# A change to a kernel

A Trainium2 kernel in raw Bass. Each change is traced through the code before it is run; then its result is given, and at the end why.

## The inputs

From the reference program:

~~~python
D_MODEL = 1024
BATCH = 1
SEQ = 512
DEPTH = 2
NSA_HEADS = 8
NSA_KV_HEADS = 2
NSA_GROUP = NSA_HEADS // NSA_KV_HEADS
HEAD_DIM = 64
ROPE_DIMS = HEAD_DIM // 4
ROPE_THETA = 500000.0
CMP_BLOCK = 32
CMP_STRIDE = 16
CMP_HIDDEN = 2 * HEAD_DIM
SLC_BLOCK = 64
SLC_TOPK = 16
WINDOW = 512
Q_BLOCK = 128
SLC_Q_CHUNK = 32
NSA_WIDTH = NSA_HEADS * HEAD_DIM
KV_WIDTH = NSA_KV_HEADS * HEAD_DIM
S5_WIDTH = 256
S5_GROUP_CH = 16
S5_GROUPS = S5_WIDTH // S5_GROUP_CH
S5_STATE = 64
N_BRANCHES = 2
N_EXPERT_GROUPS = 4
EXPERTS_PER_GROUP = 8
N_EXPERTS = N_EXPERT_GROUPS * EXPERTS_PER_GROUP
EXPERT_TOP_K = 2
EXPERT_FF = 512
MOE_BLOCK = 128
RMS_EPS = 1e-6
NEG_BIG = -1e30
IN_COLS = NSA_WIDTH + 6 * KV_WIDTH + 3 * NSA_HEADS + S5_WIDTH + N_BRANCHES * D_MODEL
kernel_name = 'hybrid_nsa_s5_hiermoe_trunk'
~~~

The reference program's inputs, by name, type and shape:

~~~text
x: float32 [1, 512, 1024]
positions: int32 [1, 512]
norm_mix: float32 [2, 1024]
norm_ffn: float32 [2, 1024]
w_in: float32 [2, 1024, 3608]
q_gain: float32 [2, 64]
k_gain: float32 [2, 64]
cmp_k_pos: float32 [2, 32, 64]
cmp_k_w1: float32 [2, 2048, 128]
cmp_k_w2: float32 [2, 128, 64]
cmp_v_pos: float32 [2, 32, 64]
cmp_v_w1: float32 [2, 2048, 128]
cmp_v_w2: float32 [2, 128, 64]
s5_a_re: float32 [2, 16, 64]
s5_a_im: float32 [2, 16, 64]
s5_log_dt: float32 [2, 16]
s5_b_re: float32 [2, 16, 64, 16]
s5_b_im: float32 [2, 16, 64, 16]
s5_c_re: float32 [2, 16, 16, 64]
s5_c_im: float32 [2, 16, 16, 64]
s5_d: float32 [2, 256]
s5_glu: float32 [2, 256, 512]
proj_nsa: float32 [2, 512, 1024]
proj_s5: float32 [2, 256, 1024]
w_out: float32 [2, 1024, 1024]
router_group: float32 [2, 1024, 4]
router_group_bias: float32 [2, 4]
router_expert: float32 [2, 1024, 32]
router_expert_bias: float32 [2, 32]
expert_gate: float32 [2, 32, 1024, 512]
expert_up: float32 [2, 32, 1024, 512]
expert_down: float32 [2, 32, 512, 1024]
~~~

## The kernel

This version passes the check below. Parts that the changes do not touch are left out, as marked.

~~~python
from contextlib import ExitStack
import itertools
import numpy as np
import concourse.bass as bass
from concourse import mybir
F32 = mybir.dt.float32
I32 = mybir.dt.int32
BF16 = mybir.dt.bfloat16
ALU = mybir.AluOpType
ACT = mybir.ActivationFunctionType
AX = mybir.AxisListType
P = 128
D = 1024
S = 512
NT = S // P
# ... lines 16 to 18 left out
KVH = 2
GRP = HEADS // KVH
DH = 64
HALF = 8
NCMP = 31
# ... lines 24 to 39 left out
SCALE = DH ** -0.5
# ... lines 41 to 59 left out
GROUPS = TOKS[0] + TOKS[1] + [("u", 0), ("u", 1)] + TOKS[2] + [("kc", 0), ("vc", 0)] + TOKS[3]
GROUPS += [x for t in range(NT) for x in (("tq", t), ("tk", t))]
GROUPS += [("hid", 0), ("hid", 1), ("cmp", 0), ("cmp", 1), ("tkc", 0)]
GIDX = {g: i for i, g in enumerate(GROUPS)}
# ... lines 64 to 71 left out
CMPB, SLC, WIN = range(3)
UNITS = [(qt, gp, br) for qt in range(NT) for gp in range(GRP // 2) for br in range(3)]
FILL_AT = [5, 4, 3, 2]
NEAR = [(t, half) for t in range(4) for half in range(2)]
NEAR_BANK = [4, 0, 6, 2]
def fill_steps():
    at = itertools.accumulate(x for u in UNITS for x in (FILL_AT[u[0]] - 1, 1))
    at = list(at)
    ends = [sum(FLEN[:i + 1]) - FILL_AHEAD for i in range(len(FILL))]
    return [next((n for n, d in enumerate(at) if d >= e), len(at)) for e in ends]
FILL_STEP = fill_steps()
GATE_S5_AT = FILL_STEP[FIDX[("z", 3)]] // 2 + 1
def fills_ending(step):
    return [i for i in range(FILLED, len(FILL)) if FILL_STEP[i] == step]
# ... lines 86 to 91 stand in the diff
    return sum((key_tiles(u) + 1 - kt % 2) // 2 for u in UNITS[:n]) + kt // 2 + 1
def trunk(nc, a, out):
    with ExitStack() as ctx:
        def sb(name, shape, dt=F32):
            return ctx.enter_context(nc.sbuf_tensor(name, shape, dt))
        sems = {"mix": [], "exp": []}
        def sem(name, part="mix"):
            s = ctx.enter_context(nc.semaphore(name))
            if part:
                sems[part].append(s)
            return s
        x = sb("x", [P, NT, D])
        h = sb("h", [P, NT, D])
        hT = sb("hT", [P, KD, S])
        raw = h
# ... lines 107 to 111 left out
        def view(at_kb, *shape):
            n = int(np.prod(shape))
            v = arena[:, int(at_kb * KB):int(at_kb * KB) + n]
            names = "abcd"[:len(shape)]
            if len(shape) == 1:
                return v
            return v.rearrange(f"p ({' '.join(names)}) -> p {' '.join(names)}", **dict(zip(names, shape)))
# ... lines 119 to 147 left out
        qT = view(64, GRP, S)
        kT = view(72, 2, S)
        w_last = view(64, KD, CW + 24)
        k2 = view(76, 2, KVH + 1, S // 2)
        w1 = view(82, 2, 16, P)
        prob = view(76, 2, GRP, S)
        pT = view(92, 4, S)
        oT = view(100, GRP, S)
        lb = view(100, 2, NST, S5L, CH)
        qn = [view(126 + 2 * t, 512) for t in range(2)] + [view(100 + 2 * t, 512) for t in range(2)]
        s5x = view(100, 2, NST, S5J)
        s5in = view(32, 2, NST, P)
# ... lines 160 to 166 stand in the diff
        sT = view(110, 2, S)
        rot_c, rot_s = (view(114 + 4 * i, NST, S5J) for i in range(2))
        zval, zsig = (view(114 + 4 * i, 2, S) for i in range(2))
        gT = view(122, 2, S)
        sq = view(122, D)
        spare = spare_slot
        w_glu = spare[:, D:2 * D].rearrange("p (k n) -> p k n", k=2)
        bbt = spare[:, 2 * D:2 * D + 512].rearrange("p (i t c) -> p i t c", i=4, t=NST)
        sbm = spare[:, 2 * D + 512:2 * D + 768].rearrange("p (i t c) -> p i t c", i=2, t=NST)
        toep = spare[:, 0:D].rearrange("p (t i c) -> p t i c", t=NST, i=S5L)
        cT = spare[:, 2 * D + 768:2 * D + 1280].rearrange("p (i k n) -> p i k n", i=2, k=2)
        dmat = spare[:, 2 * D + 1280:2 * D + 1536].rearrange("p (t c) -> p t c", t=NST)
# ... lines 179 to 188 left out
        ident = sb("ident", [P, P])
        causal = h[:, 0, 0:P]
        before = h[:, 2, 0:P]
# ... lines 192 to 197 left out
        cmpmask = h[:, 1, 0:NT * (NCMP + 1)].rearrange("p (t c) -> p t c", t=NT)
        ident_h = sb("ident_h", [P, P], BF16)
        causal_h = sb("causal_h", [P, P], BF16)
        half_i = view(125, 2).bitcast(I32)
        cmpmask_h = sb("cmpmask_h", [P, NT, NCMP + 1], BF16)
# ... lines 203 to 214 left out
        q_gain = sb("q_gain", [P, DH])
        k_gain = sb("k_gain", [P, DH])
        cpos = sb("cpos", [P, 2, CSTR])
        w_r = sb("w_r", [P, KD, NR])
        b_r = sb("b_r", [P, NR])
        sa = sb("sa", [P, 3, NST])
        scm = sb("scm", [P, 2, 2, P])
        of_half = sb("of_half", [P, 2])
        sd = sb("sd", [P, NST])
        s5v = sb("s5v", [P, 24, NST])
        pw = sb("pw", [P, 3, NST, S5L + 1])
        turnv = sb("turnv", [P, 2, 8, NST])
        bbw = sb("bbw", [P, 2, NST, 2 * SCH])
# ... lines 228 to 234 stand in the diff
        rs = sb("rs", [P, 12, NT])
        place = sb("place", [P, 9, NT, 2])
        w_far = sb("w_far", [P, NT, 2])
        w_near = sb("w_near", [P, NT, 2])
        table = sb("table", [P, 2, P], I32)
        slot_tok = sb("slot_tok", [P, 1], I32)
        slot_row = sb("slot_row", [P, 1], I32)
        g_route = sb("g_route", [P, KD])
        halves = sb("halves", [P, 2, NT])
        slot_root = halves[:, 0, 0:1]
        MAXR = S // CAP
        x_rows = nc.dram_tensor("x_rows", (S, D + NROOT), F32, kind="Internal").ap()
        y_rows = nc.dram_tensor("y_rows", (2 * S, D), F32, kind="Internal").ap()
        cnt = sb("cnt", [P, 13])
        rounds = sb("rounds", [P, 2], I32)
        bank = ctx.enter_context(nc.psum_tensor("bank", [P, 8, 512], F32))
# ... lines 251 to 275 left out
        pj_done = sem("pj_done")
# ... lines 277 to 286 left out
        chunk_done = sem("chunk_done")
        states_ready = sem("states_ready")
        y_done = sem("y_done")
        gelu_done = sem("gelu_done")
        sT_ready = sem("sT_ready")
        fill_done = sem("fill_done")
        fill_evac = sem("fill_evac")
        gsig_ready = sem("gsig_ready")
        qk_mean = sem("qk_mean")
        qk_root = sem("qk_root")
        qk_ready = sem("qk_ready")
        kcn_ready = sem("kcn_ready")
        ng_copied = sem("ng_copied")
        cpos_zero = sem("cpos_zero")
        cpos_ready = sem("cpos_ready")
        score_done = sem("score_done")
        max_ready = sem("max_ready")
        exp_done = sem("exp_done")
        p_ready = sem("p_ready")
        tr_done = sem("tr_done")
        evac_act = sem("evac_act")
        evac_dve = sem("evac_dve")
        pv_done = sem("pv_done")
        o_evac = sem("o_evac")
        merge_mm = sem("merge_mm")
        merged = sem("merged")
        out_mm = sem("out_mm")
        x_mixed = sem("x_mixed")
        logit_mm = sem("logit_mm")
        w_o_in = [sem(f"w_o_in{i}") for i in range(2)]
# ... lines 317 to 362 left out
        def last_use(c):
            if c < 3:
                return pj_done, GIDX[("tok", c + 2, NT - 1)] + 1
            if c < 5:
                return pj_done, GIDX[[("u", 1), ("vc", 0)][c - 3]] + 1
# ... lines 368 to 398 left out
        def _(pool):
# ... lines 400 to 404 left out
            step(pool.memset(ident[:, :], 0.0))
# ... lines 406 to 412 left out
            step(pool.affine_select(out=ident[:, :], in_=ident[:, :], compare_op=ALU.not_equal, fill=1.0,
# ... lines 414 to 418 left out
            step(pool.affine_select(out=cmpmask[:, :, :], in_=cmpmask[:, :, :], compare_op=ALU.is_ge, fill=BIG,
                                    base=-(CBLK - 1), pattern=[[P, NT], [-CSTR, NCMP + 1]], channel_multiplier=1))
# ... lines 421 to 425 left out
            step(pool.tensor_copy(ident_h[:, :], ident[:, :]))
            step(pool.tensor_copy(causal_h[:, :], causal[:, :]))
            step(pool.tensor_copy(cmpmask_h[:, :, :], cmpmask[:, :, :]))
            step(pool.tensor_copy(before_h[:, :], before[:, :]))
            step(pool.tensor_copy(iota_f[:, :], iota_i))
            step(pool.tensor_copy(row_f[:, :, :], row_i))
            assert n[0] == N_POOL
            pool.sem_inc(mix_clear, 1)
            pool.sem_inc(exp_clear, 1)
            with pool.Fori(0, DEPTH) as l:
                for i in range(2):
                    pool.memset(k2[:, i, KVH, :], 0.0).then_inc(cpos_zero, 1)
                pool.wait_ge(cpos_zero, 2)
                pool.wait_ge(mix_in, N_MIX_IN)
                for i in range(2):
                    pool.tensor_copy(k2[:, i, KVH, 0:CSTR], cpos[:, i, :]).then_inc(cpos_ready, 1)
                def gather(idx):
                    pool.indirect_dma_start(xrow, None, x_rows[:, :], bass.IndirectOffsetOnAxis(ap=idx, axis=0),
                                            bounds_check=S - 1, oob_is_err=False).then_inc(rows_in, 16)
                def scatter(idx):
                    pool.indirect_dma_start(y_rows[:, :], bass.IndirectOffsetOnAxis(ap=idx, axis=0), yslot, None,
                                            bounds_check=2 * S - 1, oob_is_err=False).then_inc(y_out, 16)
                pool.wait_ge(table_ready, 1)
                pool.wait_ge(x_out, 32 * NT)
                gather(table[:, 1, 0:1])
                pool.wait_ge(xg_ready, 4)
                gather(table[:, 1, 1:2])
                wait_reg(pool, left_mix, l * 4 + 4)
                for s in sems["mix"]:
                    pool.sem_clear(s)
                pool.sem_inc(mix_clear, 1)
# ... lines 457 to 483 left out
        def _(sp):
            sp.dma_start(x[:, 0, :], a["x"][0][0:P, :]).then_inc(x_tile[0], 16)
            with sp.Fori(0, DEPTH) as l:
                def small(s, dst, src):
                    sp.dma_start(dst, src, allow_slow_non_contiguous=True).then_inc(s, 16)
                def weights(c):
# ... lines 490 to 493 left out
                    if name == "proj_nsa":
                        src = lay(name, l)[:, col:col + n].rearrange("(j g d) n -> j d g n", j=KVH, g=GRP)
                        for j in range(KVH):
                            for g in range(GRP):
                                sp.dma_start(dst[DH * j:DH * j + DH, g, :], src[j, :, g, :]).then_inc(ring_in[RING_AT[c]], 16)
# ... lines 499 to 512 left out
                for g in range(2):
                    small(s5_in, sa[DH * g:DH * g + DH, 2, :], dts[g:g + 1, :].broadcast_to([DH, NST]))
# ... lines 515 to 523 left out
                for i, c in enumerate("kv"):
# ... lines 525 to 528 left out
                    small(mix_in, w2[:, i, :], lay(f"cmp_{c}_w2", l))
# ... lines 530 to 537 left out
                rows = y_rows.rearrange("(s k) d -> s k d", k=2)
                for k in range(2):
                    sp.dma_start(rows[:, k, :], a["x"][0]).then_inc(y_blank, 16)
# ... lines 541 to 555 left out
                for c in range(2):
                    cols = slice(512 * c, 512 * c + 512)
# ... lines 558 to 604 left out
        def _(pe):
# ... lines 606 to 608 left out
            def turn(t):
                pe.wait_ge(norm["mix", "h"], t + 1)
                for q in range(2):
# ... lines 612 to 614 left out
                    for k in range(4):
                        m = pe.transpose(bank[:, 4 + i % 4, P * k:P * k + P],
                                         h[:, t, P * (4 * q + k):P * (4 * q + k) + P], ident[:, :])
                    m.then_inc(norm["mix", "tr"], 1)
            def mm(dst, pairs, tap=None):
                for i, (w, m) in enumerate(pairs):
                    r = pe.matmul(dst, w, m, start=(i == 0), stop=(i == len(pairs) - 1))
                    if tap is not None and i >= len(pairs) - 4:
                        s5_step(("s5k", tap + i - (len(pairs) - 4)))
                return r
# ... lines 625 to 647 left out
            def group(g, tap=None):
                i = GIDX[g]
# ... lines 650 to 655 left out
                if kind == "u":
                    w = chunk(3)
                    r = mm(b, [(w[:, k, P * g[1]:P * g[1] + P], hT[:, k, :]) for k in range(KD)])
                elif kind in ("kc", "vc"):
                    w = chunk(4)
                    o = P * (kind == "vc")
                    r = mm(b, [(w[:, k, o:o + P], hT[:, k, :]) for k in range(KD)], tap)
                elif kind == "tok" and g[1] == 5:
                    pe.wait_ge(last_in, 16)
                    r = mm(b[:, 0:CW + 24], [(hT[:, k, P * g[2]:P * g[2] + P], w_last[:, k, :]) for k in range(KD)])
                elif kind == "tok":
                    w = chunk(g[1] - 2)
                    r = mm(b[:, 0:CW], [(hT[:, k, P * g[2]:P * g[2] + P], w[:, k, :]) for k in range(KD)], tap)
                elif kind == "hid":
                    pe.wait_ge(mix_in, N_MIX_IN)
                    pe.wait_ge(pj_evac, i)
                    pe.wait_ge(cpos_ready, 2)
                    n = KVH + 1
                    for m in range(CSTR):
                        for c in range(2):
                            r = pe.matmul(bank[:, (i + c) % NBANK, 0:n * NCMP].rearrange("p (h c) -> p h c", h=n),
                                          w1[:, c, m, :], k2[:, c, :, m:m + CSTR // 2 * (NCMP - 1) + 1:CSTR // 2],
                                          start=(m == 0), stop=(m == CSTR - 1))
                            if m == CSTR - 1 and c == 0:
                                r.then_inc(pj_done, 1)
                        if m % 4 < 3:
                            fill(1)
                    r.then_inc(pj_done, 1)
# ... lines 684 to 692 stand in the diff
                    for k in range(GRP):
                        r = pe.transpose(b[:, P * k:P * k + P], qn[t][:, P * k:P * k + P], ident[:, :])
                elif kind == "tk":
                    t = g[1]
                    for k in range(2):
                        o = 512 + 256 * k
                        r = pe.transpose(b[:, P * k:P * k + P], raw[:, t, o:o + P], ident[:, :])
                elif kind == "tkc":
                    pe.wait_ge(kcn_ready, 1)
                    r = pe.transpose(b[:, 0:NCMP], kcn[0:NCMP, :], ident[0:NCMP, 0:NCMP])
                r.then_inc(pj_done, 1)
            def s5_step(g):
                kind = g[0]
                if kind == "s5c":
                    pe.wait_ge(c_placed, 2)
                    for i in range(2):
                        for k in range(2):
                            c = P * (2 * i + k)
                            r = pe.transpose(bank[:, S5B, c:c + P], scm[:, i, k, :], ident[:, :])
                    r.then_inc(s5_tr, 1)
                elif kind == "s5l":
                    pe.wait_ge(lb_ready, 1)
                    pe.wait_ge(s5_mat, 2)
                    for i in range(2):
                        for k in range(2):
                            for j in range(4):
                                r = pe.transpose(bank[:, S5B + 2 * i + k, P * j:P * j + P],
                                                 lb[:, i, 4 * k + j, :, :].rearrange("p a b -> p (a b)"), ident[:, :])
# ... lines 721 to 731 left out
                elif kind == "s5v":
                    pe.wait_ge(s5_mat, 6)
                    pe.wait_ge(taps_ready, 10)
                    pe.wait_ge(pj_evac, GIDX[("u", 1)] + 1)
# ... lines 736 to 742 left out
                else:
                    pe.wait_ge(states_ready, 2)
                    for k, i in [(s // S5L, s % S5L) for s in range(g[1], g[2])]:
                        cols = slice(S5J * i, S5J * i + S5J)
                        for part in range(3):
                            for j in range(4):
                                t = 4 * k + j
                                w = toep[:, t, i, :] if part == 0 else s5out[:, part - 1, t, i, :]
                                m = us5[:, t, :] if part == 0 else s5x[:, part - 1, t, :]
                                r = pe.matmul(bank[CH * j:CH * j + CH, S5B + k, cols], w, m,
                                              start=(part == 0), stop=(part == 2))
                            if i == S5L - 1 and part == 2:
                                r.then_inc(y_done, 1)
                            if part < 2 or i % 2 == 0:
                                fill(1)
# ... lines 758 to 801 stand in the diff
                if n == 0:
                    pe.wait_ge(gelu_done, 2)
                turn_tile(0)
                fill(1)
                for kt in range(1, min(nt, 3)):
                    turn_tile(kt)
                for kt in range(nt):
                    if kt == 2 and nt == 4:
                        turn_tile(3)
                    add_tile(kt)
            def merge():
                ws = chunk(13)
                for m in range(KD):
# ... lines 815 to 818 left out
                    mm(bank[:, 2 * (m % 2) + 1, :], [(ws[:, k, P * m:P * m + P], sT[:, k, :]) for k in range(2)])
                    if m == 0:
                        pe.wait_ge(o_evac, 8)
                    r = mm(bank[:, 2 * (m % 2), :], [(wa[:, k, o:o + P], oT[:, k, :]) for k in range(4)])
# ... lines 823 to 836 left out
            def turn_x(t, c):
# ... lines 838 to 840 left out
                for k in range(4):
                    r = pe.transpose(bank[:, 4 + c, P * k:P * k + P], x[:, t, 512 * c + P * k:512 * c + P * k + P], ident[:, :])
# ... lines 843 to 870 left out
            def keep_at_work(n):
                for i in range(n):
                    pe.matmul(bank[:, 3, :], ident[:, :], x[:, i % NT, 0:512], start=True, stop=True)
# ... lines 874 to 906 left out
            def experts(l):
                def turn_rows():
                    for k in range(KD):
                        r = pe.transpose(bank[:, k // 4, P * (k % 4):P * (k % 4) + P],
                                         xrow[:, k:D:KD], ident[:, :])
# ... lines 912 to 922 left out
                def pair(pp, base, last):
# ... lines 924 to 928 left out
                    def matrix(dst, first, free, second_half=None):
                        if by_halves(first, last):
                            for half in range(2):
                                landed(first + half)
                                both(dst, xg, first, slice(0, FF), KD, half, second_half).then_inc(free, 1)
                        else:
                            landed(first, first + 1)
                            both(dst, xg, first, slice(0, FF), KD, None, second_half).then_inc(free, 2)
# ... lines 937 to 939 left out
                    if last:
                        pe.wait_ge(shares_ready, 1)
                        for t in range(NT):
                            r = pe.transpose(bank[:, 7, P * t:P * t + P], share[:, t, :], ident[:, :])
# ... lines 944 to 948 left out
                    for f in range(KF):
                        r = pe.transpose(bank[:, 6, P * f:P * f + P], hid[:, f:FF:KF], ident[:, :])
                    r.then_inc(at_done, 1)
                    wait_reg(pe, at_ready, it + 1)
                    for rows in range(2) if last else (None,):
                        landed(*((6 * pp + 4, 6 * pp + 5) if rows is None else (6 * pp + 4 + rows,)))
                        for half in range(2):
                            if rows != 1:
                                wait_reg(pe, y_ready, it * 2 + (1 + half))
                            r = both(bank[:, 4 + half, :], actT, 6 * pp + 4, slice(512 * half, 512 * half + 512), KF, rows)
                            if half == 0 and rows != 0:
# ... lines 960 to 987 left out
            for i in range(4):
                pe.matmul(bank[:, 3, :], ident[:, :], bbw.rearrange("p i t c -> p (i t c)"), start=True, stop=True)
# ... lines 990 to 992 left out
            for l in range(DEPTH):
# ... lines 994 to 1019 left out
                for t in range(NT):
                    group(("tq", t))
                    group(("tk", t))
# ... lines 1023 to 1034 left out
                for n in range(len(UNITS)):
                    rest = fill(FILL_AT[UNITS[n][0]] - 1, one_group=True)
                    if n + 1 < len(UNITS):
# ... lines 1038 to 1051 left out
        def _(act):
# ... lines 1053 to 1065 left out
            def ffn_norm(t):
                ffn_square(t, 0)
                for c in range(2 if t < NT - 1 else 1):
# ... lines 1069 to 1071 left out
                    act.activation(xT[:, t % 2, 4 * c:4 * c + 4, :].rearrange("p k t -> p (k t)"), bank[:, 4 + c, :], ACT.Copy)\
# ... lines 1073 to 1080 left out
            def evac(g):
                i = GIDX[g]
                act.wait_ge(pj_done, i + 1)
                b = bank[:, i % NBANK, :]
                kind = g[0]
                if kind == "u":
                    for j in range(4):
                        for i in range(S5L):
                            r = act.activation(us5[CH * (S5L - 1 - i):CH * (S5L - i), 4 * g[1] + j, :],
                                               b[CH * j:CH * j + CH, i:S:S5L], ACT.Copy)
                elif kind in ("kc", "vc"):
                    o = 1 if kind == "vc" else 0
                    for hh in range(KVH):
                        rows = slice(DH * hh, DH * hh + DH)
                        for e in range(2):
                            r = act.activation(k2[DH * e:DH * e + DH, o, hh, :], b[rows, e:S:2], ACT.Copy)
                elif kind == "tok":
                    if g[1] == 5:
                        act.activation(gsig[:, g[2], :], b[:, CW:CW + 24], ACT.Copy).then_inc(ng_copied, 1)
                    r = act.activation(raw[:, g[2], CW * (g[1] - 2):CW * (g[1] - 1)], b[:, 0:CW], ACT.Copy)
                elif kind == "hid":
                    act.activation(hb[:, g[1]:g[1] + 1], b[:, KVH * NCMP:KVH * NCMP + 1], ACT.Copy).then_inc(act_chain, 1)
                    act.wait_ge(act_chain, g[1] + 1)
# ... lines 1104 to 1110 stand in the diff
                elif kind == "tk":
# ... lines 1112 to 1118 stand in the diff
                act.wait_ge(qk_mean, t + 1)
                act.activation(qstat[:, 2, cols], qstat[:, 1, cols], ACT.Sqrt).then_inc(qk_root, 1)
            def evac_fill(i):
                act.wait_ge(fill_done, i + 1)
                kind, m = FILL[i]
                if kind == "gate":
                    r = act.activation(gates[:, m, :], bank[:, FB, :], ACT.Tanh, scale=0.5)
                elif m < 2:
                    r = act.activation(zval[:, m, :], bank[:, FB, :], ACT.Copy, scale=0.5)
                else:
                    r = act.activation(zsig[:, m - 2, :], bank[:, FB, :], ACT.Tanh, scale=0.5)
                r.then_inc(fill_evac, 1)
            def table_of(function, n):
                act.activation(hb[:, 0:1], some[:, :], function).then_inc(act_chain, 1)
                act.wait_ge(act_chain, n)
            def gelus(k):
                act.wait_ge(y_done, k + 1)
                act.activation(gT[:, k, :].rearrange("p (c i) -> p i c", i=S5L),
                               bank[:, S5B + k, :].rearrange("p (i c) -> p i c", i=S5L), ACT.Gelu_apprx_tanh)\
# ... lines 1138 to 1157 stand in the diff
                act.activation(oT[:, 2 * gp:2 * gp + 2, P * qt:P * qt + P],
                               bank[:, 6, 0:2 * P].rearrange("p (g t) -> p g t", g=2), ACT.Copy)\
                   .then_inc(o_evac, 1)
            def load_x(t):
                act.dma_start(x[:, t, :], a["x"][0][P * t:P * t + P, :]).then_inc(x_tile[t], 16)
            load_x(1)
            act.wait_ge(dve_const, N_DVE_CONST)
            act.dma_start(pos_i[:, 0:NT], a["positions"][0].rearrange("(t p) -> p t", p=P),
                          allow_slow_non_contiguous=True).then_inc(x_in, 16)
            act.dma_start(pos_i[0:NCMP, NT:NT + 1],
                          a["positions"][0, CBLK - 1:S].rearrange("(c o) -> c o", o=1)[0:(NCMP - 1) * CSTR + 1:CSTR, :],
                          allow_slow_non_contiguous=True).then_inc(x_in, 16)
            for l in range(DEPTH):
# ... lines 1171 to 1187 left out
                act.activation(s5v[:, 0, :], sa[:, 2, :], ACT.Exp).then_inc(s5_dt, 1)
                act.wait_ge(s5_ang, 1)
                act.activation(s5v[:, 4, :], s5v[:, 1, :], ACT.Exp).then_inc(s5_trig, 1)
# ... lines 1191 to 1204 left out
                act.activation(gsig.rearrange("p t n -> p (t n)"), gsig.rearrange("p t n -> p (t n)"), ACT.Tanh, scale=0.5)\
                   .then_inc(gsig_ready, 1)
                evac_fill(1)
                for t in range(NT):
                    evac(("tq", t))
                    evac(("tk", t))
# ... lines 1211 to 1228 left out
                for n in range(len(UNITS)):
# ... lines 1230 to 1234 left out
                    for i in range(4):
                        if n + 1 < len(UNITS):
                            exp(n + 1, i)
                        if i == 1 and key_tiles(UNITS[n]) > 2:
                            evac_prob(n, 2)
                    if UNITS[n][2] == WIN:
                        evac_heads(n)
                for i in fills_ending(2 * len(UNITS)):
# ... lines 1243 to 1247 left out
                act.activation(rs[:, 8:12, :].rearrange("p g t -> p t g"), lg[:, :, 0:4], ACT.Exp).then_inc(r_exp, 1)
                act.wait_ge(r_exp_in, 2)
                act.activation(rs[:, 7, :], rs[:, 6, :], ACT.Exp).then_inc(r_exp, 1)
# ... lines 1251 to 1255 left out
                with act.Fori(0, nb * PAIRS) as it:
                    wait_reg(act, gate_free, it * 2 + 2)
                    act.activation(hid, bank[:, 2, :], ACT.Silu, scale=slot_root).then_inc(silu_done, 1)
                    wait_reg(act, at_done, it + 1)
                    act.activation(actT.rearrange("p a b -> p (a b)"), bank[:, 6, :], ACT.Copy).then_inc(at_ready, 1)
                    wait_reg(act, half_done, it + 1)
                    wait_reg(act, yslot_free, it + 1)
                    act.activation(yslot[:, 0:512], bank[:, 4, :], ACT.Copy).then_inc(y_ready, 1)
                    wait_reg(act, down_free, it + 1)
                    act.activation(yslot[:, 512:1024], bank[:, 5, :], ACT.Copy).then_inc(y_ready, 1)
                leave(act, left_exp)
        @block.vector
        def _(dve):
            TT, TS, STT = dve.tensor_tensor, dve.tensor_scalar, dve.scalar_tensor_tensor
            def bc(ap, n):
                shape = list(ap.shape)
                return ap.unsqueeze(len(shape)).broadcast_to(shape + [n])
# ... lines 1273 to 1301 left out
            def angles():
# ... lines 1303 to 1307 left out
                link0.do(TT(ang, bc(posf, HALF), mid(invf[:, :], 5), ALU.mult))
                link0.do(dve.tensor_copy(cost[:, :, :], ang))
                reduce_angle(link0, cost[:, :, :], angk, ang, angc, rope_angle)
            def scale_tile(t):
                col = slice(t, t + 1)
# ... lines 1313 to 1317 left out
            def copy_turned(t):
                if t == 0:
                    dve.wait_ge(gain_in, 16)
                for i in range(2 * t, 2 * t + 2):
                    q = i % 2
                    dve.wait_ge(norm["mix", "tr"], i + 1)
                    TT(hT[:, 4 * q:4 * q + 4, P * t:P * t + P], bank[:, 4 + i % 4, :].rearrange("p (k t) -> p k t", k=4),
                       bc(g_mix[:, 4 * q:4 * q + 4], P), ALU.mult).then_inc(norm["mix", "hT"], 1)
            for l in range(DEPTH):
# ... lines 1327 to 1337 left out
                for g in range(2):
                    TS(scm[:, :, :, DH * g:DH * g + DH], c_rows, of_half[:, g:g + 1], None, ALU.mult).then_inc(c_placed, 1)
# ... lines 1340 to 1345 left out
                pr, pi, pn = pw[:, 0], pw[:, 1], pw[:, 2]
                do(TT(pr[:, :, 1], v(MAG), v(CS), ALU.mult))
# ... lines 1348 to 1352 left out
                do(TS(v(T2), pr[:, :, 1], 1.0, None, ALU.subtract))
# ... lines 1354 to 1361 left out
                for i, (f, m) in enumerate(((FRE, 0), (FIM, 1), (FRE, 1), (FIM, 0))):
                    do(TT(bbt[:, i, :, :], bc(v(f), SCH), sbm[:, m, :, :], ALU.mult))
                for i, op in ((0, ALU.subtract), (1, ALU.add)):
                    for g in range(2):
                        rows = slice(DH * g, DH * g + DH)
                        link(TT(bbw[rows, i, :, SCH * g:SCH * g + SCH], bbt[rows, 2 * i, :, :], bbt[rows, 2 * i + 1, :, :], op))
# ... lines 1368 to 1379 left out
                do(TT(v(T0), pr[:, :, 1], pr[:, :, 1], ALU.mult))
                do(TT(v(T1), pi[:, :, 1], pi[:, :, 1], ALU.mult))
                do(TT(pr[:, :, 2], v(T0), v(T1), ALU.subtract))
                do(TT(v(T2), pr[:, :, 1], pi[:, :, 1], ALU.mult))
# ... lines 1384 to 1386 left out
                r, r2 = complex_product(pr[:, :, 3:5], pi[:, :, 3:5], pr[:, :, 1:3], pi[:, :, 1:3],
                                        bc(pr[:, :, 2], 2), bc(pi[:, :, 2], 2), small_tmp)
# ... lines 1389 to 1394 left out
                r, r2 = complex_product(lb[:, 0, :, 1:S5L, :], lb[:, 1, :, 1:S5L, :],
                                        spread(bbw[:, 0], S5L - 1), spread(bbw[:, 1], S5L - 1),
                                        bc(pr[:, :, 1:S5L], CH), bc(pi[:, :, 1:S5L], CH), cut3)
# ... lines 1398 to 1400 left out
                def sums_qk(t):
                    if t < NT:
                        rows, cols, width, src = slice(0, P), slice(16 * t, 16 * t + 16), D, raw[:, t, :]
                        dve.wait_ge(pj_evac, GIDX[("tok", 5, t)] + 1)
                    else:
                        rows, cols, width, src = slice(0, NCMP), slice(64, 66), P, kcraw[0:NCMP, :]
                        dve.wait_ge(pj_evac, GIDX[("cmp", 0)] + 1)
                    do(TT(sq[rows, 0:width], src, src, ALU.mult))
                    do(dve.tensor_reduce(qstat[rows, 0, cols], sq[rows, 0:width].rearrange("p (n d) -> p n d", d=DH),
                                         AX.X, ALU.add))
                    TS(qstat[:, 1, cols], qstat[:, 0, cols], 1.0 / DH, EPS, ALU.mult, ALU.add).then_inc(qk_mean, 1)
                    dve.wait_ge(qk_root, t + 1)
                    do(dve.reciprocal(qstat[:, 0, cols], qstat[:, 2, cols]))
                def turned(x, rows, col, slot):
                    n = int(np.prod(x.shape[1:-1]))
                    x1, x2 = x[..., 0:HALF], x[..., HALF:2 * HALF]
                    tab = [y[rows, col, :] for y in (cost, sint)]
# ... lines 1418 to 1420 left out
                    tmp = [rtmp[rows, i, slot:slot + n, :] for i in range(4)]
# ... lines 1422 to 1424 left out
                def rope(parts, rows, col):
                    parts = [turned(x, rows, col, slot) for x, slot in parts]
# ... lines 1427 to 1434 left out
                def norm_qk(t):
                    r = qstat[:, 0, 16 * t:16 * t + 16]
                    Q = qn[t].rearrange("p (g d) -> p g d", d=DH)
                    K = raw[:, t, 512:1024].rearrange("p (b g d) -> p b g d", b=2, d=DH)[:, :, 0:2, :]
                    rk = r[:, 8:16].rearrange("p (b g) -> p b g", b=2)[:, :, 0:2].unsqueeze(3).broadcast_to([P, 2, 2, DH])
                    for j in range(KVH):
                        link(TT(Q.rearrange("p (g j) d -> p g j d", j=KVH)[:, :, j, :],
                                raw[:, t, 256 * j:256 * j + 256].rearrange("p (g d) -> p g d", d=DH),
                                bc(r[:, GRP * j:GRP * j + GRP], DH), ALU.mult))
                    do(TT(K, K, rk, ALU.mult))
                    link(TT(Q, Q, mid(q_gain[:, :], 8), ALU.mult))
                    do(TT(K, K, k_gain[:, :].unsqueeze(1).unsqueeze(1).broadcast_to([P, 2, 2, DH]), ALU.mult))
                    rope([(Q, 0), (K, 8)], slice(0, P), t)
# ... lines 1448 to 1460 left out
                for i, (x1, x2) in enumerate(((pr, pi), (pn, pr))):
                    link(TT(wide[0], c_re, bc(x1[:, :, 1:5], CH), ALU.mult))
                    do(TT(wide[1], c_im, bc(x2[:, :, 1:5], CH), ALU.mult))
                    do(TT(s5out[:, i], wide[0], wide[1], ALU.add))
                link(dve.memset(toep, 0.0))
                link(TT(dmat[0:CH], ident[0:CH, 0:CH].unsqueeze(1).broadcast_to([CH, NST, CH]), bc(sd[0:CH, :], CH), ALU.mult))
# ... lines 1467 to 1498 left out
                for k in range(7):
                    m = 1 << k
                    tmp = [w[:, :, 0:m] for w in s5w]
                    r, r2 = complex_product(rot_c[:, :, m:2 * m], rot_s[:, :, m:2 * m], rot_c[:, :, 0:m], rot_s[:, :, 0:m],
                                            bc(tc(k), m), bc(ts(k), m), tmp)
# ... lines 1504 to 1529 left out
                    link(dve.memset(s5x[:, :, :, 0:1], 0.0))
                    link(TT(w[0], w[1], rc, ALU.mult))
                    link(TT(w[2], w[3], rs_, ALU.mult))
                    link.sync()
                    n = S5J - 1
                    TT(s5x[:, 0, :, 1:S5J], s5w[0][:, :, 0:n], s5w[2][:, :, 0:n], ALU.subtract).then_inc(states_ready, 1)
                    dve.wait_ge(states_ready, 1)
                    link(TT(w[0], w[3], rc, ALU.mult))
                    do(TT(w[2], w[1], rs_, ALU.mult))
                    TT(s5x[:, 1, :, 1:S5J], s5w[0][:, :, 0:n], s5w[2][:, :, 0:n], ALU.add).then_inc(states_ready, 1)
                dve.wait_ge(pj_done, GIDX[("tk", NT - 1)] + 1)
                chunk_scan()
# ... lines 1542 to 1547 stand in the diff
                dve.wait_ge(gsig_ready, 1)
                do(TS(gsig, gsig, 1.0, 0.5, ALU.add, ALU.mult))
                def gate_s5():
                    dve.wait_ge(fill_evac, FIDX[("z", 3)] + 1)
                    for m in range(2):
# ... lines 1553 to 1566 stand in the diff
                    gv = gsig[:, qt, :].rearrange("p (j g b) -> p g j b", j=KVH, g=GRP)[:, 2 * gp:2 * gp + 2, :, br]
# ... lines 1568 to 1573 stand in the diff
                def evac_prob(n, kt):
                    c = first_tr(n) + kt
                    dve.wait_ge(tr_done, c + 1)
                    if c >= 4:
                        dve.wait_ge(pv_done, c - 3)
                    dve.tensor_copy(pT[:, c % 4, :], bank[:, 5, :]).then_inc(evac_dve, 1)
                for i in range(4):
                    maximum(0, i)
                for n in range(len(UNITS)):
                    weigh(n)
                    for i in range(4):
                        if n + 1 < len(UNITS):
                            maximum(n + 1, i)
                        if i % 2 and key_tiles(UNITS[n]) > i:
# ... lines 1588 to 1609 left out
                def choose(t):
# ... lines 1611 to 1614 left out
                    def first_max(src, n, top, first):
                        do(dve.tensor_reduce(top, src, AX.X, ALU.max))
                        do(STT(rt[:, 4, 0:n], src, top, desc[:, 0:n], ALU.is_equal, ALU.mult))
                        do(dve.tensor_reduce(first, rt[:, 4, 0:n], AX.X, ALU.max))
                    first_max(L[:, 0:4], 4, rs[:, 0, t:t + 1], rs[:, 1, t:t + 1])
                    do(TS(rt[:, 0, 0:4], desc[:, 0:4], rs[:, 1, t:t + 1], 1.0, ALU.is_equal, ALU.subtract))
                    do(STT(g4(rt[:, 1, :]), bc(rt[:, 0, 0:4], 8), BIG, g4(L[:, 4:NR]), ALU.mult, ALU.add))
# ... lines 1622 to 1627 left out
                    do(dve.tensor_reduce(first[0], rt[:, 4, :], AX.X, ALU.max))
# ... lines 1629 to 1631 left out
                    do(dve.tensor_reduce(first[1], rt[:, 5, :], AX.X, ALU.max))
                    do(TS(rt[:, 3, :], desc[:, :], first[1], None, ALU.is_equal))
                    TT(member[:, t, :], rt[:, 2, :], rt[:, 3, :], ALU.add).then_inc(member_ready, 1)
                def assign(t):
# ... lines 1636 to 1645 left out
                    rank = link(dve.tensor_reduce(pl(RANK), rt[:, 4:6, :], AX.X, ALU.add))
# ... lines 1647 to 1667 left out
                do(TT(w_r[:, :, :], w_r[:, :, :], bc(g_route[:, :], NR), ALU.mult))
# ... lines 1669 to 1682 left out
                do(dve.tensor_reduce(cnt[:, 8:9], bank[:, 6 + (NT - 1) % 2, 96:96 + NE], AX.X, ALU.max))
# ... lines 1684 to 1688 left out
                do(dve.tensor_reduce(cnt[:, 9:10], cnt[:, 0:8], AX.X, ALU.add))
# ... lines 1690 to 1701 left out
                do(dve.tensor_reduce(V(1), rs[:, 8:12, :].rearrange("p g t -> p t g"), AX.X, ALU.add))
# ... lines 1703 to 1715 left out
                def gain_rows(q):
                    TT(xg[:, 4 * q:4 * q + 4, :], bank[:, q, :].rearrange("p (k c) -> p k c", k=4),
                       bc(g_ffn[:, 4 * q:4 * q + 4], P), ALU.mult).then_inc(xg_ready, 1)
# ... lines 1719 to 1782 left out
                else:
                    for k in range(2):
                        TS(diag[:, k, :], ident[:, :], w_far[:, NT - 1, k:k + 1], None, ALU.mult).then_inc(diag_ready, 1)
# ... lines 1786 to 1813 left out
~~~

## The check

Each version is built for the chip and then run in the instruction-level simulator with its race detector on. The run must end, and the outputs must be finite and agree with the reference within bounds. A version can fail by a data race, a semaphore race, a deadlock, NaN or inf, wrong values, a read of memory that it has not written, or a refusal by the build. The simulator fills memory that was never written with NaN and refuses most reads of bytes that still belong to an earlier tile. The race detector takes semaphore waits and drains, with what follows from them, as order. Queue order serves between TensorE's matmuls and transposes, except in the row-tile case below; on another engine it does not order a compute instruction's write after an earlier compute instruction's read, whatever the distance. It also counts as data races, when nothing orders them, two engines on one PSUM bank and 32-partition quadrant, reads included; two matmuls from different row tiles of one tiling mode into one bank and quadrant; and two Pool instructions in which different Q7 cores both read or both write the same 16 partitions, the cores being counted from each operand's start partition. A wait on an engine's compute instruction covers its earlier compute instructions. Most reads of SBUF or PSUM bytes last written under another tensor's name are refused, padding included.

## Change 1, to the kernel above

~~~diff
--- before.py
+++ after.py
@@ -86,6 +86,8 @@
 def key_tiles(unit):
     qt, gp, br = unit
     return 1 if br == CMPB else qt + 1
+def head_cols(i):
+    return slice((NCMP + 1) * i, (NCMP + 1) * (i + 1))
 def first_tr(n):
     return sum(key_tiles(u) for u in UNITS[:n])
 def copied(n, kt):
@@ -160,7 +162,9 @@
         s5out = view(40, 2, NST, S5L, CH)
         s5w = [view(48 + 4 * i, NST, S5J) for i in range(4)]
         c_rows = view(108, 2, 2, DH)
-        kcraw, kcn, vcs = (view(108 + i / 2, P) for i in range(3))
+        kcraw, kcn = (view(108 + i / 2, P) for i in range(2))
+        vcs = view(109, DH)
+        kcT = view(108, KVH, NCMP + 1)
         gcmp = view(109.5, 2, 64)
         w2 = view(98, 2, DH)
         us5 = view(110, NST, S5J)
@@ -228,7 +232,6 @@
         stat = sb("stat", [P, 3, 4])
         qstat = sb("qstat", [P, 3, 66])
         hb = sb("hb", [P, 2])
-        kcT = sb("kcT", [P, NCMP + 1])
         nbias = sb("nbias", [P, 2, GRP])
         rsum = sb("rsum", [P, 2, GRP])
         rscale = sb("rscale", [P, 2, GRP])
@@ -684,9 +687,15 @@
                     return
                 elif kind == "cmp":
                     pe.wait_ge(pj_evac, GIDX[("hid", g[1])] + 1)
-                    for hh in range(KVH):
-                        r = mm(b[0:NCMP, DH * hh:DH * hh + DH],
-                               [(gcmp[:, g[1], NCMP * hh:NCMP * hh + NCMP], w2[:, g[1], :])])
+                    if g[1] == 0:
+                        for hh in range(KVH):
+                            r = mm(b[0:NCMP, DH * hh:DH * hh + DH],
+                                   [(gcmp[:, 0, NCMP * hh:NCMP * hh + NCMP], w2[:, 0, :])])
+                    else:
+                        for i in range(4):
+                            hh = i % 2
+                            r = mm(b[head_cols(i), 0:DH][0:NCMP],
+                                   [(gcmp[:, 1, NCMP * hh:NCMP * hh + NCMP], w2[:, 1, :])])
                 elif kind == "tq":
                     t = g[1]
                     pe.wait_ge(qk_ready, t + 1)
@@ -758,44 +767,53 @@
             def scores(n):
                 qt, gp, br = UNITS[n]
                 nk = NCMP if br == CMPB else P * (qt + 1)
-                keys = kcT[:, 0:NCMP] if br == CMPB else kT[:, br - 1, 0:nk]
+                if br == CMPB:
+                    if n:
+                        pe.wait_ge(exp_done, 4 * (n - 1) + 1)
+                    for g in range(2):
+                        pe.matmul(bank[:, 0, 64 * g:64 * g + 64], qT[:, 2 * gp + g, P * qt:P * qt + P],
+                                  kcT.rearrange("p j c -> p (j c)"), start=True, stop=False)
+                        for j in range(KVH):
+                            r = pe.matmul(bank[:, 0, head_cols(2 * g + j)], ident_h[:, :], cmpmask_h[:, qt, :], start=False, stop=(j == 1))
+                    r.then_inc(score_done, 4)
+                    return
+                keys = kT[:, br - 1, 0:nk]
                 for i in range(4):
                     g, j = 2 * gp + i // 2, i % 2
-                    if n:
-                        pe.wait_ge(exp_done, 4 * (n - 1) + i + 1)
+                    pe.wait_ge(exp_done, 4 * n if UNITS[n - 1][2] == CMPB and i == 0 else 4 * (n - 1) + i + 1)
                     rows = slice(DH * j, DH * j + DH)
                     pe.matmul(bank[:, i, 0:nk], qT[rows, g, P * qt:P * qt + P], keys[rows, :], start=True, stop=False)
                 for i in range(4):
-                    if br == CMPB:
-                        r = pe.matmul(bank[:, i, 0:nk], ident_h[:, :], cmpmask_h[:, qt, 0:NCMP], start=False, stop=True)
-                    else:
-                        r = pe.matmul(bank[:, i, P * qt:nk], ident_h[:, :], causal_h[:, :], start=False, stop=True)
+                    r = pe.matmul(bank[:, i, P * qt:nk], ident_h[:, :], causal_h[:, :], start=False, stop=True)
                     r.then_inc(score_done, 1)
             def values(n):
                 qt, gp, br = UNITS[n]
                 c0 = first_tr(n)
                 nt = key_tiles(UNITS[n])
-                w = NCMP if br == CMPB else P
                 u = n // 3
                 def turn_tile(kt):
                     c = c0 + kt
                     if copied(n, kt) > 1:
                         pe.wait_ge(evac_dve if kt % 2 else evac_act, copied(n, kt) - 1)
-                    for i in range(4):
+                    for i in range(1 if br == CMPB else 4):
                         if kt == 0:
-                            pe.wait_ge(p_ready, 4 * n + i + 1)
-                        r = pe.transpose(bank[0:w, 4 + kt % 2, P * i:P * i + P],
-                                         prob[:, n % 2, i, P * kt:P * kt + w], ident[:, :])
+                            pe.wait_ge(p_ready, 4 * n + (4 if br == CMPB else i + 1))
+                        r = pe.transpose(bank[:, 4 + kt % 2, P * i:P * i + P], prob[:, n % 2, i, P * kt:P * kt + P], ident[:, :])
                     r.then_inc(tr_done, 1)
                 def add_tile(kt):
                     c = c0 + kt
                     pe.wait_ge(evac_dve if kt % 2 else evac_act, copied(n, kt))
-                    for j in range(KVH):
-                        v = (vcs[0:NCMP, DH * j:DH * j + DH] if br == CMPB else
-                             raw[:, kt, 640 + 256 * (br - 1) + DH * j:640 + 256 * (br - 1) + DH * j + DH])
-                        r = pe.matmul(bank[DH * j:DH * j + DH, 6, 0:2 * P], v,
-                                      pT[0:w, c % 4, :].rearrange("p (g j t) -> p j g t", g=2, j=2)[:, j],
-                                      start=(br == CMPB), stop=(br == WIN and kt == nt - 1))
+                    if br == CMPB:
+                        for i in range(4):
+                            g, j = i // 2, i % 2
+                            r = pe.matmul(bank[DH * j:DH * j + DH, 6, P * g:P * g + P], vcs[head_cols(i), :][0:NCMP],
+                                          pT[head_cols(i), c % 4, 0:P][0:NCMP], start=(g == 0), stop=False)
+                    else:
+                        for j in range(KVH):
+                            v = raw[:, kt, 640 + 256 * (br - 1) + DH * j:640 + 256 * (br - 1) + DH * j + DH]
+                            r = pe.matmul(bank[DH * j:DH * j + DH, 6, 0:2 * P], v,
+                                          pT[:, c % 4, :].rearrange("p (g j t) -> p j g t", g=2, j=2)[:, j],
+                                          start=False, stop=(br == WIN and kt == nt - 1))
                     r.then_inc(pv_done, 1)
                 if br == CMPB and u >= 1:
                     pe.wait_ge(o_evac, u)
@@ -1104,7 +1122,11 @@
                     r = act.activation(gcmp[:, g[1], 0:2 * NCMP], b[:, 0:2 * NCMP], ACT.Gelu_apprx_tanh,
                                        bias=hb[:, g[1]:g[1] + 1])
                 elif kind == "cmp":
-                    r = act.activation((kcraw if g[1] == 0 else vcs)[0:NCMP, :], b[0:NCMP, 0:P], ACT.Copy)
+                    if g[1] == 0:
+                        r = act.activation(kcraw[0:NCMP, :], b[0:NCMP, 0:P], ACT.Copy)
+                    else:
+                        for i in range(4):
+                            r = act.activation(vcs[head_cols(i), :][0:NCMP], b[head_cols(i), 0:DH][0:NCMP], ACT.Copy)
                 elif kind == "tq":
                     r = act.activation(qT[:, :, P * g[1]:P * g[1] + P], b.rearrange("p (g t) -> p g t", g=GRP), ACT.Copy,
                                        scale=-SCALE)
@@ -1112,7 +1134,9 @@
                     r = act.activation(kT[:, :, P * g[1]:P * g[1] + P],
                                        b[:, 0:2 * P].rearrange("p (g t) -> p g t", g=2), ACT.Copy)
                 elif kind == "tkc":
-                    r = act.activation(kcT[:, 0:NCMP], b[:, 0:NCMP], ACT.Copy)
+                    for hh in range(KVH):
+                        rows = slice(DH * hh, DH * hh + DH)
+                        r = act.activation(kcT[rows, hh, 0:NCMP], b[rows, 0:NCMP], ACT.Copy)
                 r.then_inc(pj_evac, 1)
             def qk_roots(t):
                 cols = slice(16 * t, 16 * t + 16) if t < NT else slice(64, 66)
@@ -1138,20 +1162,23 @@
                    .then_inc(gelu_done, 1)
             def exp(n, i):
                 qt, gp, br = UNITS[n]
-                nk = NCMP if br == CMPB else P * (qt + 1)
                 if n >= 2 and i == 0:
                     act.wait_ge(tr_done, first_tr(n - 1))
-                act.wait_ge(max_ready, 4 * n + i + 1)
-                act.activation(prob[:, n % 2, i, 0:nk], bank[:, i, 0:nk], ACT.Exp, scale=-1.0,
+                act.wait_ge(max_ready, 4 * n + (4 if br == CMPB else i + 1))
+                if br == CMPB:
+                    p, s = prob[:, n % 2, 0, head_cols(i)], bank[:, 0, head_cols(i)]
+                else:
+                    p, s = (y[:, i, 0:P * (qt + 1)] for y in (prob[:, n % 2], bank))
+                act.activation(p, s, ACT.Exp, scale=-1.0,
                                bias=nbias[:, n % 2, i:i + 1], accum_out=rsum[:, n % 2, i:i + 1])\
                    .then_inc(exp_done, 1)
             def evac_prob(n, kt):
-                w = NCMP if UNITS[n][2] == CMPB else P
+                w = P if UNITS[n][2] == CMPB else 4 * P
                 c = first_tr(n) + kt
                 act.wait_ge(tr_done, c + 1)
                 if c >= 4:
                     act.wait_ge(pv_done, c - 3)
-                act.activation(pT[0:w, c % 4, :], bank[0:w, 4, :], ACT.Copy).then_inc(evac_act, 1)
+                act.activation(pT[:, c % 4, 0:w], bank[:, 4, 0:w], ACT.Copy).then_inc(evac_act, 1)
             def evac_heads(n):
                 qt, gp, br = UNITS[n]
                 act.wait_ge(pv_done, first_tr(n + 1))
@@ -1542,6 +1569,7 @@
                 sums_qk(NT)
                 K3 = kcn[0:NCMP, :].rearrange("p (g d) -> p g d", d=DH)
                 do(TT(K3, kcraw[0:NCMP, :].rearrange("p (g d) -> p g d", d=DH), bc(qstat[0:NCMP, 0, 64:66], DH), ALU.mult))
+                link(dve.memset(kcT, 0.0))
                 do(TT(K3, K3, mid(k_gain[0:NCMP, :], 2), ALU.mult))
                 rope([(K3, 0)], slice(0, NCMP), NT)
                 dve.sem_inc(kcn_ready, 1)
@@ -1553,14 +1581,20 @@
                         STT(sT[:, m, :], zsig[:, m, :], 1.0, zval[:, m, :], ALU.add, ALU.mult).then_inc(sT_ready, 1)
                 def maximum(n, i):
                     qt, gp, br = UNITS[n]
-                    nk = NCMP if br == CMPB else P * (qt + 1)
+                    nk = P * (qt + 1)
                     if n >= 2 and i == 0:
                         dve.wait_ge(exp_done, 4 * (n - 1))
+                    if br == CMPB:
+                        if i == 0:
+                            dve.wait_ge(score_done, 4 * n + 4)
+                            dve.tensor_reduce(nbias[:, n % 2, :], bank[:, 0, 0:P].rearrange("p (i c) -> p i c", i=4), AX.X, ALU.min)\
+                                .then_inc(max_ready, 4)
+                        return
                     dve.wait_ge(score_done, 4 * n + i + 1)
                     dve.tensor_reduce(nbias[:, n % 2, i:i + 1], bank[:, i, 0:nk], AX.X, ALU.min).then_inc(max_ready, 1)
                 def weigh(n):
                     qt, gp, br = UNITS[n]
-                    nk = NCMP if br == CMPB else P * (qt + 1)
+                    nk = P * (qt + 1)
                     s = rscale[:, n % 2, :]
                     dve.wait_ge(exp_done, 4 * n + 4)
                     do(dve.reciprocal(s, rsum[:, n % 2, :]))
@@ -1568,6 +1602,10 @@
                     do(TT(s.rearrange("p (g j) -> p g j", g=2), s.rearrange("p (g j) -> p g j", g=2), gv, ALU.mult))
                     if br == CMPB and qt == 0:
                         do(TS(s, s, some[:, 0:1], None, ALU.mult))
+                    if br == CMPB:
+                        pr = prob[:, n % 2, 0, 0:P].rearrange("p (i c) -> p i c", i=4)
+                        TT(pr, pr, bc(s, NCMP + 1), ALU.mult).then_inc(p_ready, 4)
+                        return
                     for i in range(4):
                         pr = prob[:, n % 2, i, 0:nk]
                         TS(pr, pr, s[:, i:i + 1], None, ALU.mult).then_inc(p_ready, 1)
~~~

### Trace

**Step 1. Hunks, in order.**
- `head_cols(i)`: new slice 32i to 32i+32.
- Views: `vcs` shrinks to DH columns at 109; `kcT` becomes `view(108, KVH, NCMP + 1)`, on top of `kcraw`. The old `kcT` tensor goes.
- `group` "cmp": for `g[1] == 1`, four matmuls go to PSUM partitions 32i..32i+30.
- `scores`: CMPB units use bank 0 only, columns 0 to 127; `score_done` rises by 4; the `exp_done` waits change.
- `values`: CMPB makes one transpose, and four matmuls into bank 6 from partitions 32i.
- ACT `evac`: `vcs` in four copies, `kcT` in two diagonal blocks.
- ACT `exp` and `evac_prob`: CMPB columns and widths.
- DVE: memset of `kcT`; one minimum and one multiply per CMPB unit, with `max_ready` and `p_ready` raised by 4.

**Step 2. Does `kcT` destroy `kcraw` too early?** `kcT` is 2 x 32 = 64 floats and `kcraw` begins at the same place with 128. The readers of `kcraw` are `sums_qk(NT)` and `do(TT(K3, kcraw...))`. The memset comes after the latter. The printed uses pair `do` with dependent next operations and `link` with independent ones, so `do` appears to wait for completion; its body is left out. Then `do(TT(K3, K3, mid(k_gain...)))` follows the memset, and its wait covers it. `kcn` at 108.5 lies outside the 64 floats. `kcn_ready`, the PE transpose and `pj_done` then lead to the ACT writes of `kcT`, so the zeros come first. Both views belong to one arena, so no name changes. The next layer's load into `c_rows`, also at 108, sits in unprinted lines and cannot be judged.

**Step 3. Is every byte of `kcT` right at its first read?** The memset covers 128 partitions x 64. ACT writes `kcT[rows, hh, 0:NCMP]`, rows 0..63 for hh = 0 and 64..127 for hh = 1. The off-diagonal blocks and column 31 stay zero. The matmul contracts 128 rows of `qT`; columns 0..31 therefore get only head j = 0 and columns 32..63 only j = 1. Arithmetic agrees.

**Step 4. Does column 31 change the softmax?** The mask uses `base=-(CBLK - 1)` and step -16: at column 31 the test value is p + 128t - 31 - 496, at most 511 - 527 = -16. It is always filled with `BIG`. Scores are negated by `scale=-SCALE`, so the minimum is taken and `BIG` vanishes in the exponential. In tile 0, rows without any key get a spurious weight, but `TS(s, s, some[:, 0:1]...)` still runs before the multiply to treat them.

**Step 5. Score accumulation in bank 0.** For g = 0, `start=True` writes columns 0..63 and the masks add to 0..31 and 32..63. For g = 1, `start=True` clears the whole bank's bits, not its data; columns 0..63 have already had their last addition. Columns 64..127 are written, then masked. Values are right. These matmuls contract all 128 rows, so no row tiles arise here.

**Step 6. Counts.** Unit 0 raises `score_done` to 4, `maximum(0, 0)` waits for 4 and raises `max_ready` to 4; the four exponentials wait for 4 and raise `exp_done` to 4. Unit 1 (SLC) waits at i = 0 for `exp_done` 4n = 4, every read of bank 0; at i = 1 its wait for 2 is already met. Unit 3 (CMPB) waits for 4*2 + 1 = 9, the bank 0 exponential of unit 2, which itself followed the minimum on that bank. The last CMPB unit, 21, waits for 81 in the same manner. `p_ready` reaches 4n + 4 by one increment. No count goes astray.

**Step 7. Probabilities and their transpose.** Four exponentials fill `prob[:, n % 2, 0, 0:128]`. The multiply has [128, 4, 32] against `bc(s, 32)`, shapes equal. One transpose fills bank 4, columns 0..127, all partitions, and ACT copies exactly that width. Head i then lies on `pT` partitions 32i..32i+31. No unwritten column is read.

**Step 8. The "cmp" group for values.** Outputs start at partitions 0, 32, 64 and 96, M = 31, K = 128. These are column tiles in four distinct quadrants; the PSUM page of the Trainium skill allows different column tiles in one bank at once on disjoint partitions. ACT copies 31 rows per quadrant into `vcs`, and the reader takes `[0:NCMP]`, so row 31 is never read. This place closes.

**Step 9. The four value matmuls.** The lines are `bank[DH * j:DH * j + DH, 6, P * g:P * g + P], vcs[head_cols(i), :][0:NCMP], pT[head_cols(i), c % 4, 0:P][0:NCMP]`. By hand:
- i = 0: g 0, j 0; operand partitions 0..30, row tile 0; output partitions 0..63, columns 0..127.
- i = 1: g 0, j 1; operands at 32, row tile 32; output 64..127, columns 0..127.
- i = 2: g 1, j 0; operands at 64, row tile 64; output 0..63, columns 128..255.
- i = 3: g 1, j 1; operands at 96; output 64..127, columns 128..255.

Accumulate bits first: i = 0 and i = 1 clear separate quadrants; i = 2 and i = 3 find their columns clear and overwrite. In strict order the sums would be right.

Is the order there? Instructions i = 0 and i = 2 use row tiles 0 and 64, with the same row and column extents, thus one tiling mode, and both write bank 6, quadrants 0 and 1. Disjoint columns do not help: the skill's PSUM page says different row tiles may not access one bank at the same time and that software must synchronise them. Between the two stands only i = 1, on another row tile, with no wait. The lone `wait_ge` on `evac_act` precedes all four, and `r.then_inc(pv_done, 1)` follows the last. Queue order does not serve across row tiles of one tiling mode in one bank and quadrant. Instructions i = 1 and i = 3, row tiles 32 and 96, conflict in quadrants 2 and 3 likewise.

The replaced code had both heads g in one matmul per j, from partitions 0..30 for either j, so its writers shared a row tile.

**Step 10. The same question for `scores` of other branches.** Heads j = 0 and j = 1 use rows 0 and 64 but banks 0 to 3 separately; each bank sees one row tile, then a full-height mask matmul. That arrangement stays free of the conflict.

**Step 11. Operand legality.** Stationary and moving operands share start partitions 32i, which the TensorE page permits at 0, 32, 64 and 96, and output starts are 0 or 64. No refusal follows from the printed lines.

**Step 12. Weighing.** Data flow, counts and masks hold as printed. The fault of step 9 occurs at the first CMPB unit and on any schedule, since nothing orders row tile 0 against row tile 64 in bank 6. The forecast is a reported data race at the value matmuls of unit 0; the unseen load of `c_rows` ranks far behind.

Verdict before the run: it fails with a data race (chance of passing: 7 in 100).

### Result

The version failed with a data race.

~~~text
PsumBankConflict: PSUM bank conflict (core 0): PE WRITE(bank) and the earlier PE WRITE(bank) both use PSUM bank 6, partitions 0-31, and nothing orders them: the earlier instruction is PE instruction #480 and engine PE is only synchronized with PE instructions through #478. PSUM collision: two Tensor Engine matmuls from different row tiles (stationary operands at SBUF partitions 0 and 64, tiling mode 32x64) write the same PSUM bank quadrant (partitions 0-63 and 0-63) without ordering. The PE array runs different row tiles of one tiling mode concurrently; on trn2 this is NRT error 1004 (PSUM_COLLISION) at 4 or more fp32 columns per matmul and silently wrong sums at 1-2 columns.
Prior Instruction I-1918 :  PE Matmult wait:S[evac_act]>=1 out=[dt.float32@bank_set+3072:[[4096, 64], [1, 128]]] in=[dt.float32@arena_set+23552:[[33280, 31], [1, 128]], dt.float32@arena_set+27904:[[33280, 31], [1, 64]]] start_tensor_calc=True stop_tensor_calc=False tile_size=(32, 64) tile_position=(0, 0) 
Current Instruction I-1920 :  PE Matmult out=[dt.float32@bank_set+3200:[[4096, 64], [1, 128]]] in=[dt.float32@arena_set+2153472:[[33280, 31], [1, 128]], dt.float32@arena_set+2157824:[[33280, 31], [1, 64]]] start_tensor_calc=False stop_tensor_calc=False tile_size=(32, 64) tile_position=(64, 0) 
~~~

## Trying a fix

Step 9 found it. Instruction I-1918 is i = 0 (row tile 0, columns 0 to 127 of bank 6) and I-1920 is i = 2 (row tile 64, columns 128 to 255), both tiling mode 32x64 on partitions 0-63. A repair is a completion wait between the two head pairs, which serves i = 3 also.

~~~diff
--- before.py
+++ after.py
@@ -311,4 +311,5 @@
         evac_dve = sem("evac_dve")
         pv_done = sem("pv_done")
+        pv_half = sem("pv_half")
         o_evac = sem("o_evac")
         merge_mm = sem("merge_mm")
@@ -807,6 +808,10 @@
                         for i in range(4):
                             g, j = i // 2, i % 2
+                            if i == 2:
+                                pe.wait_ge(pv_half, u + 1)
                             r = pe.matmul(bank[DH * j:DH * j + DH, 6, P * g:P * g + P], vcs[head_cols(i), :][0:NCMP],
                                           pT[head_cols(i), c % 4, 0:P][0:NCMP], start=(g == 0), stop=False)
+                            if i == 1:
+                                r.then_inc(pv_half, 1)
                     else:
                         for j in range(KVH):
~~~

The increment sits on i = 1, and a wait on it covers i = 0, so row tiles 64 and 96 start only after 0 and 32 have finished. `pv_half` rises once per CMPB unit, matching u + 1, and is cleared with the "mix" list. The later full-height matmuls use another tiling mode. The remaining risks are the number of semaphores and the next layer's load of `c_rows` over `kcT`, whose wait is not printed; both look small. Chance of passing: 84 in 100.

The patched version passed the check.

The run confirms that a wait between the head pairs removes the reported race and that nothing hidden behind it fails the check; the patched version was not run on a chip. The patch cures the fault and keeps the whole change. It gives up the overlap of the two pairs, including i = 1 with i = 2, which write different quadrants and needed no order. The printed code shows no other place to mend.

## Why change 1 failed

The rule comes from the PSUM page of the Trainium skill and from the check: two matmuls on different row tiles of one tiling mode may not write one bank and quadrant unordered, and queue order does not serve there. Before the change both compressed value matmuls read their operands from partition 0, so they shared a row tile and differed only in column tile. A chip would be harmed too: at this width the page and the message both give error 1004.

The trace in hindsight. The forecast was right. Step 9 decided it: it listed the row tiles, paired the writers by quadrant and set aside both the disjoint columns and the lone `evac_act` wait. The first run did not test its claim for i = 1 and i = 3, and the patched version orders both pairs with one wait. Step 2 rested on the left-out bodies of `do` and `link` and left the later `c_rows` load open; step 4 relied on the unprinted contents of `some`. The first error came at the first compressed unit, so that run said nothing of later compressed units' counts in step 6. The patched version ran to the end and passed, which bears out those counts and showed no fault at the `c_rows` load.

To carry over. When a matmul is split so that its operands start at different 32-partition offsets, list row tile, output bank and output quadrants for each piece: pieces on different row tiles of one tiling mode must be ordered by a wait, a drain or what follows from them if they share bank and quadrant, even with disjoint columns.
